# A change to a kernel

A Trainium2 kernel in raw Bass. Each change is traced through the code before it is run; then its result is given, and at the end why.

## The inputs

From the reference program:

~~~python
D_MODEL = 1024
BATCH = 1
SEQ = 512
DEPTH = 1
DEC_BATCH = 8
DEC_SEQ = 16
PAST_LEN = 512
CHUNK = 64
N_MEM = 256
EPS = 1e-6
GDN_HEADS = 4
GDN_DK = 128
GDN_DV = 128
GDN_CONV = 4
GDN_QK = GDN_HEADS * GDN_DK
GDN_V = GDN_HEADS * GDN_DV
GDN_CONV_DIM = 2 * GDN_QK + GDN_V
SC_DIM = 256
SC_GROUPS = 4
SC_CONV = 3
SB_HEADS = 4
SB_DH = 64
SB_W = SB_HEADS * SB_DH
SB_BLOCK = 128
D_MIX = GDN_V + SC_DIM + SB_W
IN_SIZES = (GDN_QK, GDN_QK, GDN_V, GDN_V, GDN_HEADS, GDN_HEADS,
            SC_DIM, SC_DIM, SC_DIM, SB_W, SB_W, SB_W)
D_IN = 2 * GDN_QK + 2 * GDN_V + 2 * GDN_HEADS + 3 * SC_DIM + 3 * SB_W
MEM_HEADS = 4
MEM_DH = 128
MEM_W = MEM_HEADS * MEM_DH
D_FF = 2816
FFN_CONV = 3
kernel_name = "hybrid_streaming_encoder_step"
F32 = jnp.float32
~~~

The reference program's inputs, by name, type and shape:

~~~text
x_prompt: float32 [1, 512, 1024]
x_sample: float32 [8, 16, 1024]
mem_prompt: float32 [1, 256, 1024]
state_gdn: float32 [1, 8, 4, 128, 128]
cache_gdn_conv: float32 [1, 8, 3, 1536]
cache_sc_conv: float32 [1, 8, 2, 256]
cache_sb_k: float32 [1, 8, 512, 4, 64]
cache_sb_v: float32 [1, 8, 512, 4, 64]
cache_mem_k: float32 [1, 8, 256, 4, 128]
cache_mem_v: float32 [1, 8, 256, 4, 128]
cache_ffn_conv: float32 [1, 8, 2, 2816]
norm_mix_g: float32 [1, 1024]
w_in: float32 [1, 1024, 3592]
gdn_conv_w: float32 [1, 4, 1536]
gdn_A_log: float32 [1, 4]
gdn_dt_bias: float32 [1, 4]
gdn_norm_g: float32 [1, 128]
sc_conv_w: float32 [1, 3, 256]
sc_norm_g: float32 [1, 256]
sb_norm_g: float32 [1, 256]
w_mix_out: float32 [1, 1024, 1024]
norm_mem_g: float32 [1, 1024]
mem_in_norm_g: float32 [1, 1024]
w_mq: float32 [1, 1024, 512]
w_mk: float32 [1, 1024, 512]
w_mv: float32 [1, 1024, 512]
mq_norm_g: float32 [1, 128]
mk_norm_g: float32 [1, 128]
w_mo: float32 [1, 512, 1024]
norm_ffn_g: float32 [1, 1024]
w_gate: float32 [1, 1024, 2816]
w_up: float32 [1, 1024, 2816]
ffn_conv_w: float32 [1, 3, 2816]
w_down: float32 [1, 2816, 1024]
~~~

## The kernel

This version passes the check below. Parts that the changes do not touch are left out, as marked.

~~~python
import concourse.bass as bass
from concourse import mybir
from contextlib import ExitStack
import math
F32 = mybir.dt.float32
F32R = mybir.dt.float32r
ALU = mybir.AluOpType
ACT = mybir.ActivationFunctionType
AX = mybir.AxisListType
P = 128
D_MODEL, SEQ, DEC_BATCH, DEC_SEQ, PAST_LEN = 1024, 512, 8, 16, 512
KD = D_MODEL // P
TOK = SEQ + DEC_BATCH * DEC_SEQ
PT = SEQ // P
NT = TOK // P
HALF = TOK // 2
N_MEM, EPS = 256, 1e-6
HEADS, DK = 4, 128
# ... lines 19 to 25 left out
CKCOL = SCOL + 3 * SC_DIM + SB_W
PAD = 3
RMAX = 14.0
RING = 6
# ... lines 30 to 36 stand in the diff
              ("dtb", 4), ("alog", 4))
LANE_AT = {}
LANES = 0
for _name, _n in LANE_SIZES:
# ... lines 41 to 43 left out
EARLY = 1152
ARENA = 16512
R0 = ARENA
R1 = R0 + NT * D_MODEL * 4
# ... lines 48 to 50 left out
CQ = R3 + 16 * TOK * 4
KT = CQ + 2 * TOK * 4
YB = KT + 2 * TOK * 4
TILE = 2048
# ... lines 55 to 60 left out
MEMV = R5 + NT * 2048 + 2 * TOK * 4 + HEADS * N_MEM * 4
def hybrid_step(nc, A, O):
    ctx = ExitStack()
    with ctx:
        at_r5 = [R5]
        def at(name, shape, offset, dt=F32):
            return nc.alloc_sbuf_tensor_at(name, shape, dt, offset=offset)
# ... lines 68 to 78 left out
        xres = at("xres", [P, NT, D_MODEL], R0)
# ... lines 80 to 82 left out
        scr = [at(f"scr{n}", [P, HEADS, P], R0 + 2048 * n) for n in range(10)]
        att_a = [at(f"att_a{n}", [P, 640], R0 + 5152 * n) for n in range(DEEP)]
        att_m = [at(f"att_m{n}", [P, 648], R0 + 5152 * n + 2560 if n < 3 else MEMV) for n in range(DEEP)]
# ... lines 86 to 89 left out
        SLOT = (EARLY, EARLY + 4096, EARLY + 8192, MEMV - 4096, RF, RF + 4096,
# ... lines 91 to 93 left out
        qbl = at("qbl", [P, 2, DEC_BATCH, 32], EARLY + 12288)
        ovs = [at(f"ovs{n}", [P, P], EARLY + 14336 + 512 * n) for n in range(2)]
        XT = [at(f"XT{n}", [P, HEADS, P], EARLY + TILE * n) for n in range(NT)]
        qkD = [at(f"qkD{n}", [P, HEADS, P], EARLY + TILE * (NT + n) if n < 2 else RF + TILE * (n - 2)) for n in range(NT)]
# ... lines 98 to 105 stand in the diff
        kmT = [at(f"kmT{n}", [P, HEADS, N_MEM], EARLY + 4096 * n if n < 3 else R5 + 3328 + 4096 * (n - 3) if n < 5
                  else R1 + 4096 * (n - 5)) for n in range(DEC_BATCH)]
        vmask = [at(f"vmask{n}", [P, DEC_BATCH, P], R5 + 4096 * n) for n in range(2)]
        apart_q, apart_w = [at("apart_q", [P, 2, HEADS, P], R1), at("apart_w", [P, 2, HEADS, P], R1 + 2 * TILE)]
        smp_vn, smp_o = [at(f"smp{n}", [P, HEADS, P], R1 + TILE * (4 + n)) for n in range(2)]
        rsrc = [[at(f"rsrc{n}{m}", [P, HEADS, P], CQ + TILE * (2 * n + m)) for m in range(2)] for n in range(2)]
        sqG = [at(f"sqG{n}", [P, TOK], CQ + TOK * 4 * n) for n in range(2)]
# ... lines 113 to 117 left out
        qdiag = [at(f"qdiag{n}", [P, HEADS, P], EARLY + TILE * n) for n in range(2)]
# ... lines 119 to 126 left out
        cq = at("cq", [P, 2, TOK], CQ)
        cq_odd = [at(f"cq_odd{n}", [P, SEQ], o) for n, o in enumerate((R0 + 18016, R3 + 38912))]
# ... lines 129 to 132 left out
        xhi = at("xhi", [P, KD, TOK], R0, F32R)
        xlo = at("xlo", [P, KD, TOK], R3 + KD * TOK * 4, F32R)
        SQX = (0, 1, 2, 1)
        mrow = [at(f"mrow{n}", [P, D_MODEL], CQ + 4096 * n) for n in range(2)]
# ... lines 137 to 150 left out
        pz = [at(f"pz{n}", [P, HEADS, 2, P], RF + 2 * TILE * n) for n in range(2)]
        act = at("act", [P, FT, TOK], R3)
        half_block = KD // 2
        S_HI = [EARLY + 5120 * n for n in range(3)] + [R0 + 14848]
        S_LO = [R5 + 3328 + 5120 * n for n in range(3)]
        shi = [at(f"shi{n}", [P, half_block, HALF], o, F32R) for n, o in enumerate(S_HI)]
        u1, u2, u3 = [at(f"u{n + 1}", [P, HALF], R5 + 3328 + 15360 + HALF * 4 * n) for n in range(3)]
        v1, v2, v3 = [at(f"v{n + 1}", [P, HALF], (RF + 3 * TILE, R0 + 12288, R0 + 13568)[n]) for n in range(3)]
        lead_hi, lead_lo = [at(f"lead_{n}", [P, LEAD, TOK], R0 + LEAD * TOK * 4 * i, F32R) for i, n in enumerate(("hi", "lo"))]
        first_hi, first_lo = [at(f"first_{n}", [P, FIRST, TOK], EARLY + FIRST * TOK * 4 * i, F32R) for i, n in enumerate(("hi", "lo"))]
# ... lines 161 to 163 left out
        w8pad = at("w8pad", [P, KD, 32], MEMV)
        memkT = keep("memkT", [P, HEADS, N_MEM])
        assert at_r5[0] == MEMV
# ... lines 167 to 169 left out
        LTb = [at(f"LTb{n}", [P, HEADS, BLOCK], at_cb + BT * n) for n in range(NT)]
        smp_v, smp_kb, smp_kd = [at(f"smp_{n}", [P, HEADS, P], o) for n, o in
                                 (("v", at_cb), ("kb", at_cb + 2688), ("kd", RF + 3 * TILE))]
# ... lines 173 to 180 left out
        lmask = keep("lmask", [P, LEVELS, P])
        at_ones = at_r5[0] - (5 + LEVELS) * P * 4
        T_AT = {"gate": (R0, R0 + 6144), "up": (RF, at_ones)}
# ... lines 184 to 186 left out
        S_LO.append(at_r5[0])
        slo = [at(f"slo{n}", [P, half_block, HALF], o, F32R) for n, o in enumerate(S_LO)]
        sraw = [at(f"sraw{n}", [P, half_block, HALF], o) for n, o in enumerate(S_LO)]
        xq = {(0, 0): at("xq11", [P, half_block, HALF], RF), (0, 1): at("xq12", [P, half_block, HALF], at_ones),
              (1, 0): at("xq21", [P, half_block, HALF], R3 + 51200), (1, 1): at("xq22", [P, half_block, HALF], R3 + 46080)}
        bident = keep("bident", [P, BLOCK])
# ... lines 193 to 230 left out
        bank = [ctx.enter_context(nc.psum_tensor(f"bank{b}", [P, 512], F32)) for b in range(8)]
        bank_full = [sem(f"bank_full{b}") for b in range(8)]
        bank_free = [sem(f"bank_free{b}") for b in range(8)]
        w_loaded = [sem(f"w_loaded{n}") for n in range(3)]
        s = {n: sem(n) for n in (
# ... lines 236 to 239 left out
            "lt_ready", "xt0_ready", "xb_ready", "xt_zero", "lb_ready", "lm_ready", "kd_ready", *[f"v_cache_loaded{n}" for n in range(DEC_BATCH)],
# ... lines 241 to 246 left out
        def flat(t):
            return t[:, :, :].rearrange("p a b -> p (a b)")
# ... lines 249 to 259 left out
        def last_level(i):
            return LEVELS - 2 if i < PT else SAMPLE_LEVELS - 1
        def half64(g):
            return slice(BLOCK * g, BLOCK * g + BLOCK)
        def packed(b):
            return bank[b][:, 0:HEADS * BLOCK].rearrange("p (a b) -> p a b", a=HEADS)
# ... lines 266 to 272 left out
        use = {}
        rings = {"all": tuple(range(8)), "main": (0, 1, 2, 3, 4, 5), "long": (6, 7), "bulk": (0, 1, 2), "woven": (3, 4, 5), "few": (0, 1), "cq": (5, 7, 0, 1), "out": (0, 1, 2, 3, 4), "sums": (5, 6, 7), "tail": (5, 6, 7, 0, 1, 2, 3, 4), "gdn": (2, 3, 4, 5, 6, 7)}
# ... lines 275 to 278 left out
        def filled(eng, key):
            b, n = use[key]
            eng.wait_ge(bank_full[b], n)
            return b
        def evacuated(eng, key):
            b, n = use[key]
            eng.wait_ge(bank_free[b], n)
        def on_dve(i):
            return i not in B_OUT[0]
# ... lines 288 to 309 left out
        def cols(w, c0, n=256):
            blocks.append((w[:, c0:c0 + n].rearrange("(k p) c -> p k c", p=P), KD, n))
            return len(blocks) - 1
        def rows(w, k0, nk, c0):
            blocks.append((w[k0 * P:(k0 + nk) * P, c0:c0 + 512].rearrange("(k p) c -> p k c", p=P), nk, 512))
# ... lines 315 to 321 left out
        B_OUT = [[rows(A["w_mix_out"], k, 4, 512 * h) for k in (4, 0)] for h in range(2)]
# ... lines 323 to 331 left out
        def wv(t, i):
            _, nk, n = blocks[i]
            if t is whi and i == B_GU[0][0]:
                return whi_gate[:, :].rearrange("p (k c) -> p k c", k=nk)
            return t[i % len(t)][:, 0:nk * n].rearrange("p (k c) -> p k c", k=nk)
        NI = 20
# ... lines 338 to 344 stand in the diff
        EVENTS = NI + 3
        FIRST_EVENT = 3
        EVENT_AT = {FIRST_EVENT + e * (len(UNITS) - 1 - FIRST_EVENT) // (EVENTS - 1): e for e in range(EVENTS)}
        assert len(EVENT_AT) == EVENTS
        SQUARE_AT = {u: c for c, u in enumerate((21, 22, 23, 24, 25, 26, 27, 28))}
# ... lines 350 to 356 stand in the diff
            T = nc.tensor
            def take(key, long=False, at=None):
                at = "long" if long else at or ring[0]
                b = rings[at][ring_at[at] % len(rings[at])]
                ring_at[at] += 1
                turns[b] += 1
                use[key] = (b, turns[b])
                if turns[b] > 1:
                    pe.wait_ge(bank_free[b], turns[b] - 1)
                return b
            def done(ins, key):
                ins.then_inc(bank_full[use[key][0]], 1)
# ... lines 369 to 372 left out
            def across(name, i, hi, lo, cs=(0, 1), ready=lambda c, k: None):
                lo_cut(pe, i)
                wh, wl = wv(whi, i), wv(wlo, i)
                for c in cs:
                    keys = [(name, c, h) for h in range(2)]
                    bs = [take(k) for k in keys]
                    for k in range(KD):
                        ready(c, k)
                        for w, parts in ((wh, (hi, lo)), (wl, (hi,))):
                            for h in range(2):
                                for a in parts:
                                    ins = T.matmul(bank[bs[h]][:, 0:HALF], w[:, k, c * P:(c + 1) * P],
                                                   a[:, k, h * HALF:(h + 1) * HALF],
                                                   start=(k == 0 and w is wh and a is hi),
                                                   stop=(k == KD - 1 and w is wl))
                                if k == KD - 1 and w is wl:
                                    done(ins, keys[h])
                ends[i] = ("bank", keys[1])
            def across_half(name, i, h):
# ... lines 392 to 394 left out
                for c in range(2):
# ... lines 396 to 399 left out
                        T.matmul(o, wh[:, k, cs], hhi[:, k, hs], start=(k == 0), stop=False)
                        T.matmul(o, wh[:, k, cs], hlo[:, k, hs], start=False, stop=False)
                        ins = T.matmul(o, wl[:, k, cs], hhi[:, k, hs], start=False, stop=(k == KD - 1))
# ... lines 403 to 424 stand in the diff
                nk = sum(blocks[i][1] for i in blks)
                k = 0
                for i in blks:
                    cut(pe, i)
                    wh, wl = wv(whi, i), wv(wlo, i)
                    for kk in range(blocks[i][1]):
                        if ready:
                            ready(half, k)
                        hi, lo = left(half, k)
# ... lines 434 to 447 left out
            def rows_tiles(name, half, blks, left, ts):
# ... lines 449 to 451 left out
                for i in blks:
# ... lines 453 to 455 left out
                    for b, t in zip(bs, ts):
                        tt = slice(t * P, (t + 1) * P)
                        for kk in range(blocks[i][1]):
                            hi, lo = left(half, k + kk)
# ... lines 460 to 514 left out
            def values_of_pair(n0, n1, hp, i):
# ... lines 516 to 519 left out
                for j in range(i + 1):
                    for h2, n in enumerate((n0, n1)):
# ... lines 522 to 608 left out
            def turn_keys():
                for t in range(NT):
                    evacuated(pe, ("ck", 0, t))
                for hp in range(2):
                    for g, ts in enumerate(((0, 1, 2, 3), (4,))):
                        b = take(("kT", hp, g))
                        for j, t in enumerate(ts):
                            ins = T.transpose(bank[b][:, j * P:(j + 1) * P], ckv[:, t, hp * P:(hp + 1) * P], ident[:, :])
                        done(ins, ("kT", hp, g))
            def square_sums():
                pe.wait_ge(s["consts"], 1)
                bs = [take(("l2", h)) for h in range(2)]
                for part in range(2):
                    pe.wait_ge(s["sq_ready"], 4 * part + 4)
                    for h in range(2):
# ... lines 624 to 626 left out
                        if part == 1:
                            done(ins, ("l2", h))
            def norm_columns():
                for h in range(2):
                    evacuated(pe, ("l2", h))
# ... lines 632 to 637 left out
            for u, (name, i, c, h) in enumerate(UNITS):
                unit(name, i, c, h)
# ... lines 640 to 646 left out
                if u not in EVENT_AT:
                    continue
# ... lines 649 to 653 left out
                if turned is not None:
                    turn_probs(turned)
                if back is not None and is_sample(back):
                    turn_values(back)
                if valued is not None:
                    values(valued)
                if scored is not None:
                    scores(scored)
            ring[0] = "gdn"
            def decay_rows(i):
                b = take(("gcol", i))
                T.matmul(bank[b][:, 0:4], (uptri if i < PT else up16)[:, :], gdec[:, i, :], start=True, stop=True)
                if i == PT:
                    T.matmul(bank[b][:, 8:8 + HEADS * DEC_BATCH], ones[:, :], flat(gown), start=True, stop=True)
# ... lines 668 to 671 left out
                done(T.matmul(bank[b][:, :], ones[:, :], flat(rsrc[i % 2][0]), start=True, stop=True), ("grow", i))
# ... lines 673 to 680 left out
            def beta_rows(i):
                pe.wait_ge(s["beta_src"], i + 1)
                b = take(("brow", i))
                done(T.matmul(bank[b][:, :], ones[:, :], flat(rsrc[i % 2][1]), start=True, stop=True), ("brow", i))
            for n in range(4):
                fill()
            pe.wait_ge(s["gates"], 1)
            decay_rows(0)
            for i in range(NT):
                if i > 0:
                    fill()
                else:
                    key_products(0)
                if i + 1 < NT:
                    decay_rows(i + 1)
                if i > 0:
# ... lines 697 to 710 stand in the diff
                    b = take((name, i))
# ... lines 712 to 730 stand in the diff
                b = take(("X", LEVELS - 2, i))
# ... lines 732 to 746 stand in the diff
                for h in range(HEADS):
                    ins = T.matmul(packed(b)[upper, h, :], Xb[i][lower, h, :], XT[i][lower, h, lower], start=True, stop=True)
                done(ins, ("dX", LEVELS - 1, i))
            def w_part(i):
                evacuated(pe, ("dX", (LEVELS if i < PT else SAMPLE_LEVELS) - 1, i))
# ... lines 752 to 754 left out
                for h in range(HEADS):
                    ins = T.matmul(bank[b][:, h * P:(h + 1) * P], kb[:, h, :], XT[i][:, h, :], start=True, stop=True)
# ... lines 757 to 763 left out
            def by_sample(b, h, left):
                for b2 in range(2):
                    for p in range(DEC_BATCH // 2):
                        r = slice(32 * p, 32 * p + 32)
                        ins = T.matmul(bank[b][r, h * P:(h + 1) * P], left[:, b2, h, r], stS[:, 2 * p + b2, h, :],
                                       start=False, stop=(b2 == 1), skip_group_check=True)
                return ins
            def sample_new():
# ... lines 772 to 775 left out
                for h in range(HEADS):
                    T.matmul(bank[b][:, h * P:(h + 1) * P], XT[PT][:, h, :], smp_v[:, h, :], start=(h == 0), stop=False,
# ... lines 778 to 807 left out
            turn_vk(1)
            for i in range(PT):
# ... lines 810 to 815 left out
                for h in range(HEADS):
                    o = bank[b][:, h * P:(h + 1) * P]
                    ins = T.matmul(o, XT[i][:, h, :], scr[i % 2][:, h, :], start=True, stop=(i == 0))
# ... lines 819 to 838 left out
                if i + 2 < PT:
                    turn_vk(i + 2)
# ... lines 841 to 859 left out
            down("out", 0, B_OUT[0], left_y, NT, ready_y)
            ring[0] = "tail"
            rows_tiles("out", 1, B_OUT[1], left_y, (0, 1))
            for n in range(2, NT):
                rows_tiles("out", 1, B_OUT[1], left_y, (n,))
# ... lines 865 to 1072 left out
        def _(sp):
# ... lines 1074 to 1095 left out
            for i in range(3, B_OUT[0][0]):
# ... lines 1097 to 1127 left out
            for i in B_OUT[0]:
# ... lines 1129 to 1132 left out
            load_w(B_OUT[1][0])
# ... lines 1134 to 1145 left out
            load_w(B_OUT[1][1])
# ... lines 1147 to 1203 left out
        def _(pool):
# ... lines 1205 to 1211 left out
            upper, lower = half64(0), half64(1)
# ... lines 1213 to 1215 left out
            sel(out=ident[:, :], in_=ident[:, :], compare_op=ALU.not_equal, fill=1.0, base=0, pattern=[[-1, P]],
                channel_multiplier=1).then_inc(s["ident_ready"], 1)
            def cut_lo(i):
                pool.wait_ge(s["w_hi_ready"], i + 1)
                G.tensor_tensor(wv(wlo, i), wv(wraw, i), wv(whi, i).bitcast(F32), ALU.subtract)\
# ... lines 1221 to 1241 left out
            sel(out=uptri[:, :], in_=ones[:, :], compare_op=ALU.is_ge, fill=0.0, base=0, pattern=[[1, P]],
                channel_multiplier=-1)
            sel(out=own8[:, :], in_=own8[:, :], compare_op=ALU.is_ge, fill=0.0, base=0, pattern=[[-DEC_SEQ, DEC_BATCH]],
# ... lines 1245 to 1247 left out
            link(sel(out=s16, in_=s16, compare_op=ALU.is_ge, fill=0.0, base=0, pattern=grid, channel_multiplier=1))
            link(sel(out=s16, in_=s16, compare_op=ALU.is_ge, fill=0.0, base=DEC_SEQ - 1,
                     pattern=[[DEC_SEQ, DEC_BATCH], [0, DEC_SEQ]], channel_multiplier=-1))
            s64 = same64[:, :].rearrange("p (a b) -> p a b", a=2)
            link(sel(out=s64, in_=s64, compare_op=ALU.is_ge, fill=0.0, base=0, pattern=[[-64, 2], [0, 64]],
                     channel_multiplier=1))
            link(sel(out=s64, in_=s64, compare_op=ALU.is_ge, fill=0.0, base=63, pattern=[[64, 2], [0, 64]],
                     channel_multiplier=-1))
            sel(out=own8[:, :], in_=own8[:, :], compare_op=ALU.is_ge, fill=0.0, base=DEC_SEQ - 1,
# ... lines 1257 to 1260 left out
            for l in range(1, LEVELS):
# ... lines 1262 to 1264 left out
                ins = sel(out=v, in_=u, compare_op=ALU.is_ge, fill=0.0, base=0, pattern=[[-m, P // m], [0, m]],
# ... lines 1266 to 1268 left out
            for l in range(LEVELS):
                up = lmask[:, l + 1, :] if l < LEVELS - 1 else uptri[:, :]
                link(G.tensor_tensor(lmask[:, l, :], up, lmask[:, l, :], ALU.subtract))
            link(G.tensor_copy(lmask[lower, 0:LEVELS - 1, upper], lmask[lower, 0:LEVELS - 1, lower]))
            link(G.tensor_copy(bident[upper, :], ident[upper, upper]))
            link(G.tensor_copy(bident[lower, :], ident[lower, lower]))
            link(G.tensor_tensor(newi[:, 0:P], same16[:, :], up16[:, :], ALU.subtract))
# ... lines 1276 to 1281 left out
            for n in past:
                evacuated(pool, ("z", n, 0))
                for t, v in ((att_a, 0.0), (att_m, 1.0)):
                    own = t[n % DEEP][:, 512:640]
                    ins = sel(out=own, in_=own, compare_op=ALU.is_ge, fill=v, base=-1, pattern=[[-1, P]], channel_multiplier=1)
# ... lines 1287 to 1293 left out
            def level_mask(n):
                l, i = LM_ORDER[n]
                if n >= LM_RING:
                    filled(pool, ("Y",) + LM_ORDER[n - LM_RING])
                G.tensor_tensor(lmb[n % LM_RING][:, :, :], LTb[i][:, :, :], spread(lmask[:, l, upper], 1, [P, HEADS, BLOCK]),
                                ALU.mult).then_inc(s["lm_ready"], 1)
# ... lines 1300 to 1309 left out
            for i in range(NT):
                if i + 1 < NT:
                    decays(i + 1)
                pool.wait_ge(s["lb_ready"], i + 1)
                link(G.tensor_tensor(XTb[i][:, :, :], LTb[i][:, :, :], spread(lmask[:, 0, upper], 1, [P, HEADS, BLOCK]), ALU.mult))
                G.tensor_tensor(XTb[i][:, :, :], spread(bident[:, :], 1, [P, HEADS, BLOCK]), XTb[i][:, :, :], ALU.subtract)\
# ... lines 1316 to 1324 stand in the diff
                        ins = G.memset(XT[j][:, :, :], 0.0)
                    ins.then_inc(s["xt_zero"], 1)
            passed(pool, B_SB)
            G.memset(apart_w[:, :, :, :], 0.0)
            G.memset(apart_q[:, :, :, :], 0.0).then_inc(s["apart_zero"], 1)
            for i in B_OUT[0]:
# ... lines 1331 to 1337 left out
            for n, f in enumerate(GN):
# ... lines 1339 to 1341 left out
                G.tensor_tensor(mxlo[:, f, :], mixed(f), mxhi[:, f, :].bitcast(F32), ALU.subtract)\
# ... lines 1343 to 1353 left out
            def weight_sums(kind, j):
# ... lines 1355 to 1358 left out
                G.tensor_tensor(t[:, 0], corner(w, 0, 1), corner(w, 0, 0), ALU.subtract)
                G.tensor_tensor(corner(w, 0, 1), corner(w, 1, 1), corner(w, 0, 1), ALU.subtract).then_inc(s["traw_" + kind], 1)
                pool.wait_ge(s["traw_" + kind], 2 * seventh(kind, j) - 1)
                link(G.tensor_tensor(t[:, 1], corner(w, 1, 1), t[:, 0], ALU.subtract))
                G.tensor_tensor(t[:, 2], corner(w, 1, 0), t[:, 1], ALU.subtract).then_inc(s["traw_" + kind], 1)
# ... lines 1364 to 1368 left out
        def _(act_e):
# ... lines 1370 to 1376 left out
            def cut_hi(i):
                e.wait_ge(w_loaded[i % 3], 16 * (i // 3 + 1))
                if i == B_GU[0][0]:
                    filled(e, ("ms", PT, 1))
                elif i >= 2:
                    passed(e, i - 2)
                kind, j = SEVEN_BLOCKS.get(i, (None, 0))
                if kind:
                    e.wait_ge(s["traw_" + kind], 2 * seventh(kind, j) - 1)
                V(wv(whi, i), wv(wraw, i), ACT.Copy).then_inc(s["w_hi_ready"], 1)
                if kind:
                    e.wait_ge(s["traw_" + kind], 2 * seventh(kind, j))
                    V(thi[kind][:, :, :, :], traw[kind][:, :, :, :], ACT.Copy).then_inc(s["thi_" + kind], 1)
# ... lines 1390 to 1416 left out
            cut_hi(1)
            token_square(2)
            token_square(3)
            cut_hi(B_CQ)
# ... lines 1421 to 1462 left out
            def sb_in(n):
# ... lines 1464 to 1471 left out
                for g, (c0, c1) in enumerate(((640 - w, 640),) if kind == "p" else ((0, 512), (512, 640))):
# ... lines 1473 to 1488 left out
            cut_hi(B_SC)
# ... lines 1490 to 1502 left out
            def keys_out():
                for hp in range(2):
                    for g, (c0, w) in enumerate(((0, SEQ), (SEQ, P))):
# ... lines 1506 to 1524 left out
            for u, (name, i, c, h) in enumerate(UNITS):
                if c == 0 and h == 0:
                    cut_hi(i + 1)
                key, ct = (name, c, h), (u - 8) // 2
                scored, turned, valued, back = items_at(EVENT_AT[u]) if u in EVENT_AT else (None,) * 4
                if turned is not None:
                    sb_turned(turned)
                if valued is not None and is_sample(valued):
# ... lines 1533 to 1543 left out
                if scored is not None:
# ... lines 1545 to 1554 left out
                if u == SUMS_AT:
                    to_sbuf(sumrow, [("l2", h) for h in range(2)])
            cut_hi(B_Z[1])
# ... lines 1558 to 1586 left out
            def blocks_out(i):
                e.wait_ge(s["lt_ready"], i + 1)
                for g in range(2):
                    ins = V(LTb[i][half64(g), :, :], LT[i][half64(g), :, half64(g)], ACT.Copy)
                ins.then_inc(s["lb_ready"], 1)
            for i in range(NT):
# ... lines 1593 to 1606 left out
                if i + 2 < NT:
                    decay_source(i + 2)
                z_out(3 + i)
                if i >= 1:
# ... lines 1611 to 1627 stand in the diff
                V(Xb[i][upper, :, :], packed(b)[upper, :, :], ACT.Copy).then_inc(bank_free[b], 1)
            for i in range(PT):
                b = filled(e, ("Y", LEVELS - 1, i))
                V(Xb[i][lower, :, :], packed(b)[lower, :, :], ACT.Copy, scale=-1.0).then_inc(bank_free[b], 1)
# ... lines 1632 to 1663 left out
            cut_hi(B_OUT[0][1])
# ... lines 1665 to 1681 left out
            for n in range(4, 8):
                group_rms(n)
                y_hi(n)
                if n == 5:
                    cut_hi(B_OUT[1][0])
# ... lines 1687 to 1693 left out
            cut_hi(B_OUT[1][1])
# ... lines 1695 to 1698 left out
            for n in range(NT):
                if n == PT:
                    cut_hi(B_MK[0])
                    cut_hi(B_MK[1])
# ... lines 1703 to 1706 left out
            cut_hi(B_MQ[0])
            cut_hi(B_MQ[1])
# ... lines 1709 to 1722 left out
            cut_hi(B_MV[0])
# ... lines 1724 to 1729 left out
            cut_hi(B_MV[1])
# ... lines 1731 to 1735 left out
            cut_hi(B_MO[0][0])
# ... lines 1737 to 1765 left out
            for i in range(NT):
# ... lines 1767 to 1774 left out
                if i == 1:
                    cut_hi(B_MO[1][0])
                if i >= 3:
                    square_rows(i - 3, 12, "mo", junk3)
                if i == 3:
                    cut_hi(B_GU[0][0])
# ... lines 1781 to 1789 left out
            cut_hi(27)
# ... lines 1791 to 1802 left out
            def first_tap(ct):
# ... lines 1804 to 1806 left out
                first = PAD - 2
                V(fcst[:, ct, 0:2], t[:, PAD + SEQ - 2:PAD + SEQ], ACT.Copy)
                V(fcst[:, ct, 2:].rearrange("p (b t) -> p b t", b=DEC_BATCH), conv_s(t)[:, :, PAD + DEC_SEQ - 2:], ACT.Copy)
                V(out[:, 0:SEQ], t[:, first:first + SEQ], ACT.Copy, scale=w)
                V(out[:, SEQ:TOK].rearrange("p (b t) -> p b t", b=DEC_BATCH), conv_s(t)[:, :, first:first + DEC_SEQ],
# ... lines 1812 to 1815 left out
            for j in range(FT // 2):
# ... lines 1817 to 1821 left out
                if j > 0:
                    cut_hi(gu_block("up", j))
                for c in range(2):
                    ct = 2 * j + c
                    if j in SEVEN["gate"]:
                        first_tap(ct)
                        continue
# ... lines 1829 to 1843 left out
                cut_hi(28 + 2 * j)
# ... lines 1845 to 1866 left out
        def _(dve):
# ... lines 1868 to 1873 left out
            def cut_lo(i):
# ... lines 1875 to 1878 left out
                V.tensor_tensor(wv(wlo, i), wv(wraw, i), wv(whi, i).bitcast(F32), ALU.subtract)\
# ... lines 1880 to 1882 left out
            def lo_part(kind, n, hi, lo):
                for g in range(2):
                    lo_part.count += 1
                    dve.wait_ge(s["h_hi_ready"], lo_part.count)
                    b, _ = use[(kind, n, g)]
                    V.tensor_tensor(lo[:, 4 * g:4 * g + 4], quad(b), hi[:, 4 * g:4 * g + 4].bitcast(F32), ALU.subtract)\
# ... lines 1889 to 1893 left out
            def hidden_lo(k):
                dve.wait_ge(s["hhi_ready"], k + 1)
                V.tensor_tensor(hlo[:, k, :], xT[:, k, :], hhi[:, k, :].bitcast(F32), ALU.subtract).then_inc(s["hlo_ready"], 1)
            def token_lo(k):
                dve.wait_ge(s["xhi_ready"], k + 1)
                V.scalar_tensor_tensor(out=xlo[:, k, :], in0=xT[:, k, :], scalar=gains[:, 0, k:k + 1],
                                       in1=xhi[:, k, :].bitcast(F32), op0=ALU.mult, op1=ALU.subtract).then_inc(s["xlo_ready"], 1)
# ... lines 1901 to 1909 left out
            first = BLK // 2
            dve.wait_ge(s["w_first"], 16)
            link(V.tensor_copy(whi[0][:, 0:first], wraw[0][:, 0:first]))
            V.tensor_tensor(wlo[0][:, 0:first], wraw[0][:, 0:first], whi[0][:, 0:first].bitcast(F32), ALU.subtract)\
# ... lines 1914 to 1918 left out
            V.tensor_tensor(wlo[0][:, first:BLK], wraw[0][:, first:BLK], whi[0][:, first:BLK].bitcast(F32), ALU.subtract)\
# ... lines 1920 to 1953 left out
            def conv(t, out, w, taps, state, npads, taken=None):
                first = PAD + 1 - taps
# ... lines 1956 to 1963 left out
                for k in range(1 if taken else 0, taps):
                    a, bb = t[:, first + k:first + k + SEQ], ts[:, :, first + k:first + k + DEC_SEQ]
# ... lines 1966 to 2007 left out
            def gate_yb(c, h):
                b = filled(dve, ("sB", c, h))
                hs = slice(h * HALF, (h + 1) * HALF)
                V.tensor_tensor(yb[:, c, hs], yb[:, c, hs], bank[b][:, 0:HALF], ALU.mult).then_inc(bank_free[b], 1)
# ... lines 2012 to 2040 left out
            def log_norms():
                evacuated(dve, ("norms", 0))
                link(V.tensor_tensor(ratio[:, :, :], lnr[:, :, :, 1], lnr[:, :, :, 0], ALU.subtract))
# ... lines 2044 to 2048 left out
            for u, (name, i, c, h) in enumerate(UNITS):
# ... lines 2050 to 2052 left out
                if u == 1:
                    b = filled(dve, ("gates", 2))
                    V.tensor_copy(flat(gba), bank[b][:, 0:8 * NT]).then_inc(bank_free[b], 1)
# ... lines 2056 to 2077 left out
            def decay_part(i):
                b = filled(dve, ("gcol", i))
                link(V.tensor_tensor(gcs[:, i, 0, :], bank[b][:, 0:4], lnr[:, i, :, 1], ALU.subtract))
                V.tensor_tensor(gcs[:, i, 3, :], bank[b][:, 0:4], lnr[:, i, :, 1], ALU.add)
                V.tensor_tensor(gcs[:, i, 2, :], bank[b][:, 4:8], gcs[:, i, 0, :], ALU.subtract)
                if i < PT:
                    ins = V.tensor_copy(gcs[:, i, 1, :], bank[b][:, 4:8])
                else:
                    ins = V.tensor_copy(flat(etotS), bank[b][:, 8:8 + HEADS * DEC_BATCH])
                ins.then_inc(bank_free[b], 1)
                b = filled(dve, ("grow", i))
                if i >= 2:
                    dve.wait_ge(s["dtu_ready"], i - 1)
                for h in range(HEADS):
# ... lines 2092 to 2097 stand in the diff
                if i + 1 < NT:
                    decay_part(i + 1)
                dve.wait_ge(s["small_exp"], i + 1)
                V.tensor_tensor(bege[:, i, :], bege[:, i, :], beta[:, i, :], ALU.mult)
# ... lines 2102 to 2110 left out
                b = filled(dve, ("brow", i))
                V.tensor_tensor(LT[i][:, :, :], LT[i][:, :, :], quad(b), ALU.mult).then_inc(bank_free[b], 1)
                evacuated(dve, ("grow", i))
                er = scr[6 + i % 2]
# ... lines 2115 to 2120 stand in the diff
                if 2 <= i < PT:
                    filled(dve, ("dS", i - 2))
                V.tensor_tensor(slots[0][:, :, :], quad(b), spread(beta[:, i, :], 2, [P, HEADS, P]), ALU.mult)\
                    .then_inc(bank_free[b], 1)
                b = filled(dve, ("Kt", i))
                V.tensor_tensor(slots[1][:, :, :], quad(b), spread(bege[:, i, :], 2, [P, HEADS, P]), ALU.mult)\
# ... lines 2127 to 2154 stand in the diff
            for i in range(PT):
                b = filled(dve, ("dX", LEVELS - 1, i))
                V.tensor_copy(XT[i][half64(0), :, half64(1)], packed(b)[half64(0), :, :]).then_inc(bank_free[b], 1)
# ... lines 2158 to 2209 left out
            for h in range(HEADS):
# ... lines 2211 to 2213 left out
                if h == 1:
                    cut_lo(B_OUT[1][0])
# ... lines 2216 to 2230 left out
            for n in range(NT):
                add_res("out", 0, n)
                if n == 2:
                    cut_lo(B_OUT[1][1])
            dve.wait_ge(s["gm_loaded"], 16)
            dve.wait_ge(s["mem_hi"], 1)
            for k in range(KD):
                ins = V.scalar_tensor_tensor(out=mlo[:, k, :], in0=memT[:, k, :], scalar=gains[:, 1, k:k + 1],
                                             in1=mhi[:, k, :].bitcast(F32), op0=ALU.mult, op1=ALU.subtract)
# ... lines 2240 to 2281 left out
            def om_part(i):
                dve.wait_ge(s["om_hi"], i + 1)
                b, _ = use[("om", i)]
                c = slice(i * P, (i + 1) * P)
                V.tensor_tensor(omlo[:, :, c], quad(b), omhi[:, :, c].bitcast(F32), ALU.subtract).then_inc(bank_free[b], 1)
# ... lines 2287 to 2342 left out
            def act_lo(n):
# ... lines 2344 to 2346 left out
                V.tensor_tensor(lo, act[:, k, :], hi.bitcast(F32), ALU.subtract).then_inc(s["alo_ready"], 1)
            def token_sums():
# ... lines 2349 to 2359 left out
                V.tensor_tensor(raw[2], x(0, 0), x(1, 0), ALU.subtract)
                link(V.tensor_tensor(raw[1], raw[0], x(0, 0), ALU.subtract))
                V.tensor_tensor(raw[3], x(0, 1), raw[1], ALU.subtract).then_inc(s["s_raw"], 4)
            def token_sums_lo():
                for n in range(4):
                    dve.wait_ge(s["s_hi"], n + 1)
                    V.tensor_tensor(slo[n][:, :, :], sraw[n][:, :, :], shi[n][:, :, :].bitcast(F32), ALU.subtract)\
                        .then_inc(s["s_lo"], 1)
            def weight_sums(kind, j):
# ... lines 2369 to 2374 left out
                V.tensor_tensor(t[:, 0], corner(w, 0, 1), corner(w, 0, 0), ALU.subtract)
                V.tensor_tensor(corner(w, 0, 1), corner(w, 1, 1), corner(w, 0, 1), ALU.subtract).then_inc(s["traw_" + kind], 1)
                dve.wait_ge(s["traw_" + kind], 2 * seventh(kind, j) - 1)
                link(V.tensor_tensor(t[:, 1], corner(w, 1, 1), t[:, 0], ALU.subtract))
                V.tensor_tensor(t[:, 2], corner(w, 1, 0), t[:, 1], ALU.subtract).then_inc(s["traw_" + kind], 1)
# ... lines 2380 to 2523 left out
def kernel(**inputs):
# ... lines 2525 to 2531 left out
    for name, a in given.items():
        arrays[f"in_{name}"] = _np.ascontiguousarray(a)
        A[name] = nc.dram_tensor(f"in_{name}", a.shape, F32, kind="ExternalInput").ap()
# ... lines 2535 to 2539 left out
    for name, first in (("gdn_conv", 3), ("sc_conv", 2), ("ffn_conv", 2)):
# ... lines 2541 to 2544 left out
~~~

## The check

Each version is built for the chip and then run in the instruction-level simulator with its race detector on. The run must end, and the outputs must be finite and agree with the reference within bounds. A version can fail by a data race, a semaphore race, a deadlock, NaN or inf, wrong values, a read of memory that it has not written, or a refusal by the build. The simulator fills memory that was never written with NaN and refuses most reads of bytes that still belong to an earlier tile.

## Change 1, to the kernel above

~~~diff
--- before.py
+++ after.py
@@ -30,7 +30,7 @@
 BLK = 2048
 LEVELS = 7
 BLOCK = 64
-LM_RING = 10
+LM_RING = 12
 X_PARTS = 4
 SAMPLE_LEVELS = 4
 LANE_SIZES = (("w8", 64), ("cacheT", 288), ("cacheS", 32), ("gmk", 128), ("gcw", 48), ("scw", 6), ("gout", 8), ("gmq", 1),
@@ -98,8 +98,8 @@
         LT = [at(f"LT{n}", [P, HEADS, P], R5 + TILE * n) for n in range(NT)]
         BT = TILE // 2
         XTb = [at(f"XTb{n}", [P, HEADS, BLOCK], R0 + TILE * (1, 1, 3, 3, 5)[n] + BT * (n % 2)) for n in range(NT)]
-        Xb = [at(f"Xb{n}", [P, HEADS, BLOCK], R0 + TILE * (7, 7, 9, 9, 5)[n] + BT * (n % 2 if n < PT else 1)) for n in range(NT)]
-        lmb = [at(f"lmb{n}", [P, HEADS, BLOCK], CQ + BT * ((n + 8) % LM_RING)) for n in range(LM_RING)]
+        Xb = [at(f"Xb{n}", [P, HEADS, BLOCK], MEMV - 4096 + BT * n if n < PT else R0 + TILE * 5 + BT) for n in range(NT)]
+        lmb = [at(f"lmb{n}", [P, HEADS, BLOCK], MEMV + BT * n if n < PT else CQ + BT * (n - PT)) for n in range(LM_RING)]
         stS = at("stS", [P, DEC_BATCH, HEADS, P], R1 + 20480)
         stP = [at(f"stP{n}", [P, HEADS, P], R1 + 20480 + 16384 + 2048 * n) for n in range(2)]
         mkraw = [at(f"mkraw{n}", [P, 2, 512], R1 + 12288 + 4096 * n if n < 7 else EARLY) for n in range(DEC_BATCH)]
@@ -338,7 +338,6 @@
         SB_ITEMS = [("p", h, i) for i in range(PT) for h in (0, 1)] + [("s", p, None) for p in range(4)] \
             + [("p", h, i) for i in reversed(range(PT)) for h in (2, 3)]
         N_S = 2 * PT
-        TILES_AT = [list(range(NT)) if l < SAMPLE_LEVELS else list(range(PT)) for l in range(LEVELS)]
         GN = (4, 5, 6, 7, 0, 1, 2, 3)
         UNITS = [(name, i, c, h) for name, i in [("sC", B_SC), ("sx", B_SX)] + [(("qkv", n), b) for n, b in enumerate(B_QKV)]
                  for c in range(2) for h in range(2)]
@@ -350,7 +349,10 @@
         SUMS_AT = 29
         FILL = [(("z", n), b, c, h) for n, b in enumerate(B_Z) for c in range(2) for h in range(2)] \
             + [("sB", B_SB, c, h) for c in range(2) for h in range(2)]
-        LM_ORDER = [(l, i) for l in range(1, LEVELS - 1) for i in TILES_AT[l]]
+        LM_ORDER = [(l, i) if i < PT else (l - 1, i) for l in range(1, LEVELS - 1)
+                    for i in (range(NT) if 1 < l <= SAMPLE_LEVELS else range(PT))]
+        LAG = 2
+        HALF_FILLS = (1, 7, 12, 17)
         block = ctx.enter_context(nc.Block())
         @block.tensor
         def _(pe):
@@ -403,22 +405,31 @@
                     done(ins, (name, c, h))
                 if h == 1:
                     ends[i] = ("bank", (name, 1, 1))
-            def unit(name, i, c, h, at="bulk"):
-                if c == 0 and h == 0:
+            def unit(name, i, c, h, at="bulk", ks=range(KD)):
+                if c == 0 and h == 0 and ks[0] == 0:
                     lo_cut(pe, i)
                 wh, wl = wv(whi, i), wv(wlo, i)
                 hs, cs = slice(h * HALF, (h + 1) * HALF), slice(c * P, (c + 1) * P)
-                o = bank[take((name, c, h), at=at)][:, 0:HALF]
-                for k in range(KD):
+                o = bank[take((name, c, h), at=at) if ks[0] == 0 else use[name, c, h][0]][:, 0:HALF]
+                for k in ks:
                     T.matmul(o, wh[:, k, cs], hhi[:, k, hs], start=(k == 0), stop=False)
                     T.matmul(o, wh[:, k, cs], hlo[:, k, hs], start=False, stop=False)
                     ins = T.matmul(o, wl[:, k, cs], hhi[:, k, hs], start=False, stop=(k == KD - 1))
+                if ks[-1] < KD - 1:
+                    return
                 done(ins, (name, c, h))
                 if c == 1 and h == 1:
                     ends[i] = ("bank", (name, c, h))
             fills = iter(FILL)
             def fill():
                 unit(*next(fills), at="few")
+            halved = []
+            def half_fill():
+                if not halved:
+                    halved.append(next(fills))
+                    unit(*halved[0], at="few", ks=range(KD // 2))
+                else:
+                    unit(*halved.pop(), at="few", ks=range(KD // 2, KD))
             def down(name, half, blks, left, tiles, ready=None, behind=lambda i: None, cut=lo_cut):
                 keys = [(name, half, t) for t in range(tiles)]
                 bs = [take(k) for k in keys]
@@ -697,14 +708,31 @@
                     key_products(i)
                 beta_rows(i)
             fill()
-            fill()
             pe.wait_ge(s["silu_done"], 12)
-            def by_block(b, left, right):
+            def level_products(n):
+                y = dx = None
+                if n < len(LM_ORDER):
+                    l, i = LM_ORDER[n]
+                    pe.wait_ge(s["lm_ready"], n + 1)
+                    pe.wait_ge(s["xb_ready"], n + 1)
+                    y = packed(take(("Y", l, i)))
+                if n >= LAG:
+                    l2, i2 = LM_ORDER[n - LAG]
+                    evacuated(pe, ("Y", l2, i2))
+                    dx = packed(take(("dX", l2, i2)))
                 for h in range(HEADS):
-                    for g in range(2):
-                        ins = T.matmul(packed(b)[half64(g), h, :], left[half64(g), h, :], right[half64(g), h, :],
-                                       start=True, stop=True)
-                return ins
+                    if y is not None:
+                        for g in range(2):
+                            last_y = T.matmul(y[half64(1 - g), h, :], lmb[n % LM_RING][half64(g), h, :],
+                                              Xb[i][half64(g), h, :], start=True, stop=True)
+                        if h == HEADS - 1:
+                            done(last_y, ("Y", l, i))
+                    if dx is not None:
+                        for g in range(2):
+                            last_dx = T.matmul(dx[half64(g), h, :], Xb[i2][half64(g), h, :], XTb[i2][half64(g), h, :],
+                                               start=True, stop=True)
+                        if h == HEADS - 1:
+                            done(last_dx, ("dX", l2, i2))
             def turn_vk(i):
                 tt = slice(i * P, (i + 1) * P)
                 for name, f0 in (("Vt", 8), ("Kt", 4)):
@@ -712,19 +740,12 @@
                     for h in range(HEADS):
                         ins = T.transpose(bank[b][:, h * P:(h + 1) * P], qkvz[:, f0 + h, tt], ident[:, :])
                     done(ins, (name, i))
-            for l in range(1, LEVELS - 1):
-                for i in TILES_AT[l]:
-                    n = LM_ORDER.index((l, i))
-                    pe.wait_ge(s["lm_ready"], n + 1)
-                    pe.wait_ge(s["xb_ready"], n + 1)
-                    b = take(("Y", l, i))
-                    done(by_block(b, lmb[n % LM_RING], Xb[i]), ("Y", l, i))
-                if l == 1:
-                    fill()
-                for i in TILES_AT[l]:
-                    evacuated(pe, ("Y", l, i))
-                    b = take(("dX", l, i))
-                    done(by_block(b, Xb[i], XTb[i]), ("dX", l, i))
+            for n in range(len(LM_ORDER) + LAG):
+                level_products(n)
+                if n in HALF_FILLS:
+                    half_fill()
+            turn_vk(PT)
+            fill()
             upper, lower = half64(0), half64(1)
             for i in range(PT):
                 evacuated(pe, ("dX", LEVELS - 2, i))
@@ -732,15 +753,13 @@
                 for h in range(HEADS):
                     ins = T.transpose(packed(b)[upper, h, :], XT[i][upper, h, upper], ident[upper, upper])
                 done(ins, ("X", LEVELS - 2, i))
-            turn_vk(PT)
-            fill()
+            turn_vk(0)
             for i in range(PT):
                 evacuated(pe, ("X", LEVELS - 2, i))
                 b = take(("Y", LEVELS - 1, i))
                 for h in range(HEADS):
                     ins = T.matmul(packed(b)[lower, h, :], LT[i][upper, h, lower], Xb[i][upper, h, :], start=True, stop=True)
                 done(ins, ("Y", LEVELS - 1, i))
-            turn_vk(0)
             for i in range(PT):
                 evacuated(pe, ("Y", LEVELS - 1, i))
                 b = take(("dX", LEVELS - 1, i))
@@ -1316,9 +1335,9 @@
                     .then_inc(s["xt0_ready"], 1)
                 if i + 2 < NT:
                     beta_source(i + 2)
-                if i < 2:
+                if i < PT:
                     level_mask(i)
-            for n in range(2, len(LM_ORDER)):
+            for n in range(PT, len(LM_ORDER)):
                 level_mask(n)
                 if n == LM_RING - 1:
                     for j in range(NT):
@@ -1611,17 +1630,17 @@
                     blocks_out(i - 1)
                 if i == 3:
                     cut_hi(B_SB)
+            cut_hi(B_OUT[0][0])
             blocks_out(PT)
+            for l, i in LM_ORDER:
+                b = filled(e, ("Y", l, i))
+                for g in range(2):
+                    ins = V(Xb[i][half64(g), :, :], packed(b)[half64(1 - g), :, :], ACT.Copy)
+                ins.then_inc(bank_free[b], 1)
             evacuated(e, (("z", 1), 1, 1))
             for j in range(4):
                 V(qkvz[:, 12 + j, :], qkvz[:, 12 + j, :], ACT.Silu)
             e.preload_act_table_set(LN_EXP)
-            for l in range(1, LEVELS - 1):
-                for i in TILES_AT[l]:
-                    b = filled(e, ("Y", l, i))
-                    V(Xb[i][:, :, :], packed(b), ACT.Copy).then_inc(bank_free[b], 1)
-                if l == 4:
-                    cut_hi(B_OUT[0][0])
             upper, lower = half64(0), half64(1)
             for i in range(PT):
                 b = filled(e, ("X", LEVELS - 2, i))
@@ -2092,6 +2111,10 @@
                     ins = V.tensor_scalar(scr[4 + i % 2][:, h, :], bank[b][:, h * P:(h + 1) * P], gcs[:, i, 0, h:h + 1], RMAX,
                                           ALU.subtract, ALU.min)
                 ins.then_inc(s["dif_ready"], 1)
+            def turn_blocks(i, first=True):
+                if first:
+                    dve.wait_ge(s["xt0_ready"], i + 1)
+                V.transpose(flat(Xb[i]), flat(XTb[i])).then_inc(s["xb_ready"], 1)
             decay_part(0)
             for i in range(NT):
                 tt = slice(i * P, (i + 1) * P)
@@ -2115,6 +2138,8 @@
                 V.tensor_tensor(qkvz[:, 0:HEADS, tt], qkvz[:, 0:HEADS, tt], er[:, :, :], ALU.mult).then_inc(s["lt_ready"], 1)
                 if i == 3:
                     cut_lo(B_SB)
+                if i >= 1:
+                    turn_blocks(i - 1)
             def vk_part(i):
                 b = filled(dve, ("Vt", i))
                 slots = (smp_v, smp_kb, smp_kd) if i == PT else (scr[i % 2], scr[2 + i % 2], scr[4 + i % 2])
@@ -2127,28 +2152,25 @@
                     .then_inc(s["kd_ready"], 1)
                 V.tensor_tensor(slots[2][:, :, :], quad(b), spread(kdec[:, i, :], 2, [P, HEADS, P]), ALU.mult)\
                     .then_inc(bank_free[b], 1)
-            def turn_blocks(i):
-                V.transpose(flat(Xb[i]), flat(XTb[i])).then_inc(s["xb_ready"], 1)
-            for i in range(NT):
-                dve.wait_ge(s["xt0_ready"], i + 1)
-                turn_blocks(i)
             gate_yb(0, 0)
-            gate_yb(0, 1)
-            for l in range(1, LEVELS - 1):
-                if l == 1:
+            for n, (l, i) in enumerate(LM_ORDER):
+                if n == PT:
+                    turn_blocks(PT)
+                if n == 8:
+                    gate_yb(0, 1)
+                if n == 18:
                     gate_yb(1, 0)
-                for i in TILES_AT[l]:
-                    b = filled(dve, ("dX", l, i))
-                    if l < last_level(i):
-                        V.tensor_tensor(XTb[i][:, :, :], XTb[i][:, :, :], packed(b), ALU.subtract).then_inc(bank_free[b], 1)
-                        evacuated(dve, ("dX", l, i))
-                        turn_blocks(i)
-                        continue
-                    dve.wait_ge(s["xt_zero"], 1)
-                    for g in range(2):
-                        ins = V.tensor_tensor(XT[i][half64(g), :, half64(g)], XTb[i][half64(g), :, :], packed(b)[half64(g), :, :],
-                                              ALU.subtract)
-                    ins.then_inc(bank_free[b], 1)
+                b = filled(dve, ("dX", l, i))
+                if l < last_level(i):
+                    V.tensor_tensor(XTb[i][:, :, :], XTb[i][:, :, :], packed(b), ALU.subtract).then_inc(bank_free[b], 1)
+                    evacuated(dve, ("dX", l, i))
+                    turn_blocks(i, first=False)
+                    continue
+                dve.wait_ge(s["xt_zero"], 1)
+                for g in range(2):
+                    ins = V.tensor_tensor(XT[i][half64(g), :, half64(g)], XTb[i][half64(g), :, :], packed(b)[half64(g), :, :],
+                                          ALU.subtract)
+                ins.then_inc(bank_free[b], 1)
             vk_part(PT)
             gate_yb(1, 1)
             vk_part(0)
~~~

### Trace

1. Hunks in order.
   - `LM_RING` 10 to 12.
   - `Xb[0..3]` to `MEMV - 4096 + BT*n`, `Xb[4]` to `R0 + TILE*5 + BT`. `lmb[0..3]` to `MEMV + BT*n`, `lmb[4..11]` to `CQ + BT*(n-4)`.
   - `TILES_AT` dropped. New `LM_ORDER`, `LAG = 2`, `HALF_FILLS`.
   - PE: `unit` gains `ks`; `half_fill`; two `fill()` calls removed; `level_products` replaces `by_block`; `turn_vk(PT)` and `turn_vk(0)` moved.
   - Pool: masks 0..3 in the tile loop; XT memset now at n = 11.
   - ACT: `cut_hi(B_OUT[0][0])` before `blocks_out(PT)`, Silus after the levels, Y copies shift by 64 partitions.
   - DVE: `turn_blocks` in the tile loop; a single loop over `LM_ORDER`; `gate_yb` calls moved.

2. `LM_ORDER`. l=1 gives (1,0..3), n=0..3. l=2 gives (2,0..3),(1,4), n=4..8. l=3 gives (3,0..3),(2,4), n=9..13. l=4 gives (4,0..3),(3,4), n=14..18. l=5 gives (5,0..3), n=19..22. That is 23 products. The old list was 15 + 8 = 23 as well, and the sample tile gets levels 1, 2, 3, with `last_level(4)` = 3. Nothing is missing.

3. Does `xb_ready >= n+1` mean the right tile? The DVE loop turns tiles 0..3, counts 1..4, for n=0..3. DVE n=0..3 turns them again, counts 5..8, for n=4..7. At n == 4, `turn_blocks(PT)` comes first, count 9, and n=8 is (1,4). DVE n=4..8 gives 10..14 for n=9..13; n=9..13 gives 15..19 for n=14..18; n=14..17 gives 20..23 for n=19..22. n=18 and n=19..22 are last levels without a turn. Every count matches its tile.

4. Can PE wait for ever? Step 4 needs DVE n=0, whose dX is issued at step 2. Step 8 needs DVE past n=3, whose dX is issued at step 5. Step 13 needs DVE n=8, issued at step 10, behind `gate_yb(0, 1)`, whose fill ends after step 7. Step 22 needs DVE n=17, issued at step 19. Each need lies behind PE's position.

5. Banks. Ring "gdn" has 2..7. From step 3 on, Y(n) reuses Y(n-3)'s bank, freed by ACT, and dX(n-2) reuses dX(n-5)'s, freed by DVE. At the tail dX(21) takes Y(20)'s bank and dX(22) takes dX(18)'s; DVE n=18 first runs `gate_yb(1, 0)`, whose fill ended after step 17. `turn_vk(PT)` takes Y(21)'s and dX(19)'s banks. The four X transposes follow. `turn_vk(0)` takes the Vt/Kt banks of PT, freed by `vk_part(PT)`. Y of level 6 takes the X banks. dX of level 6 starts on Vt(0)'s bank, freed by `vk_part(0)`, which DVE runs before those dX. No circle.

6. Fills. FILL has 8 + 4 = 12. Used: 4 before the loop, 4 in it, 1 after, 2 in halves (1/7 and 12/17), 1 after `turn_vk(PT)`: 12. Does splitting break the sum? The first half runs k=0..3 with start at k=0; the second takes `use[name, c, h][0]`, k=4..7, and only that one calls `done`. No other take from banks 0 and 1 lies between, and the level products are on 2..7, so no `first_mm` clears those bits (the Trainium skill's PSUM page: the clear covers only the output's bank and quadrants). Fill 11 needs `gate_yb(0, 0)`, before the DVE level loop; fill 12 needs `gate_yb(0, 1)`, at n=8. `lo_cut` is skipped only for later pieces of the block.

7. The level matmuls. Y writes `y[half64(1 - g)]` from rows `half64(g)`; dX writes `dx[half64(g)]`. Do different row tiles meet in one bank and quadrant? In the Y bank g=0 writes partitions 64-127 and g=1 writes 0-63; dX keeps its halves apart in another bank. The PSUM page's collision is per bank and quadrant, so it is avoided. `done(last_y)` hangs on the last Y matmul, and the TensorE page says matmuls complete in program order. At n=23 and 24 `y` is None and neither `l` nor `i` is used.

8. Does the swap come back right? ACT copies `packed(b)[half64(1 - g)]` to `Xb[i][half64(g)]`: g=0's product sits in the lower half and lands in the upper. Values are as before. Both operands start at 0 or 64, and PSUM to SBUF is open to ScalarE. The bank is freed after the second copy, and PE reads Xb for dX only after `evacuated`. DVE overwrites Xb only after `filled` on that dX.

9. Addresses. lmb 0..3 cover MEMV to MEMV+4096, Xb 0..3 cover MEMV-4096 to MEMV: adjacent, not overlapping. `memkT` ends at MEMV, so Xb lies exactly on its 4096 bytes; its projections come after the out blocks. The earlier occupants, SLOT entry 3, `att_m[3]` and `w8pad`, belong to the unit phase or come before it. Is their last use ordered before the writes? Pool reaches `level_mask(0)` behind `lb_ready`, ACT, `lt_ready` and DVE's `filled` on `brow`, which PE issues after the units. `at_cb` is in left-out lines, so where LTb lies against MEMV is not shown.

10. lmb 4..11 end at CQ+8192 and cover `rsrc`. Pool writes them after its tile loop, past `lb_ready` 5, so PE finished `beta_rows(4)`. Masks 12..22 wait for Y(n-12), the reader of the slot. Masks 4..11 need no wait. The memset runs at n=11 and DVE needs `xt_zero` at n=18. `Xb[4]` uses the second half of scr5, `XTb[4]` the first; both are written after tile 3's decays.

11. DVE's early turns: at the end of iteration i, `xt0_ready >= i` needs ACT's `blocks_out(i-1)` in iteration i, behind `z_out(3+i)`, i.e. PE's fill at the start of iteration i. DVE has already taken `brow(i)`, issued later by PE. Pool's `decays(i)` comes before that XTb, and its inputs come from DVE iteration i-1. It closes on the printed part.

12. ACT: does the early `cut_hi(B_OUT[0][0])` block? `passed(e, i - 2)` points, if the blocks are consecutive, to z block 1, finished by fill 8 in PE iteration 4, before anything that needs `blocks_out(PT)`. SP's lines before that load are left out. The late Silus touch `qkvz[12..15]`, which no level product, vk transpose or q scaling reads, and precede ACT's X copies. Copy stands in every table set, so the levels need no load.

13. Weighing: counts, banks, fills and halves agree. The riskiest new access is Xb and lmb at MEMV-4096 and MEMV, written inside the tile loop; the `lb_ready`/`xt0_ready` waits close it against the unit phase. The left-out SP and `at_cb` lines remain as residue. The forecast is a pass.

Verdict before the run: it passes the check (chance of passing: 79 in 100).

### Result

The version passed the check.

## Why change 1 passed

A near version failed with a data race:

~~~text
RaceCondition: Single-core race (core 0)
WRITE(lmb2_120) without proper synchronization with prior op READ(rsrc00_153) which is PE instruction #1504, but this WRITE is only synchronized with PE instructions through #1500.
Prior Instruction I-2071 :  PE Matmult wait:S[bank_free2]>=15 out=[dt.float32@bank2_set:[[512, 128], [1, 512]]] in=[dt.float32@rsrc00_153_set:[[512, 128], [1, 512]], dt.float32@ones_258_set:[[128, 128], [1, 128]]] start_tensor_calc=True stop_tensor_calc=True tile_size=(128, 128) tile_position=(0, 0)  update:S[bank_full2]++1
[cut]
~~~

From that version to this one:

~~~diff
--- before.py
+++ after.py
@@ -31,5 +31,5 @@
 LEVELS = 7
 BLOCK = 64
-LM_RING = 10
+LM_RING = 12
 X_PARTS = 4
 SAMPLE_LEVELS = 4
@@ -100,5 +100,5 @@
         XTb = [at(f"XTb{n}", [P, HEADS, BLOCK], R0 + TILE * (1, 1, 3, 3, 5)[n] + BT * (n % 2)) for n in range(NT)]
         Xb = [at(f"Xb{n}", [P, HEADS, BLOCK], MEMV - 4096 + BT * n if n < PT else R0 + TILE * 5 + BT) for n in range(NT)]
-        lmb = [at(f"lmb{n}", [P, HEADS, BLOCK], CQ + BT * ((n + 8) % LM_RING)) for n in range(LM_RING)]
+        lmb = [at(f"lmb{n}", [P, HEADS, BLOCK], MEMV + BT * n if n < PT else CQ + BT * (n - PT)) for n in range(LM_RING)]
         stS = at("stS", [P, DEC_BATCH, HEADS, P], R1 + 20480)
         stP = [at(f"stP{n}", [P, HEADS, P], R1 + 20480 + 16384 + 2048 * n) for n in range(2)]
~~~

The easiest break is in where the level masks live while the tile loop still runs. Pool now writes masks 0 to 3 inside that loop, and `rsrc` fills CQ to CQ+8192, read by PE in `done(T.matmul(bank[b][:, :], ones[:, :], flat(rsrc[i % 2][0])`.

The line that holds is `MEMV + BT * n if n < PT else CQ + BT * (n - PT)`. The four early masks cover MEMV to MEMV+4096, off `rsrc`. Masks 4 to 11 cover CQ to CQ+8192, but Pool writes them only after its loop, past `pool.wait_ge(s["lb_ready"], i + 1)` with value 5. That count follows `lt_ready` 5 and DVE's use of `brow` of tile 4, whose matmul is itself PE's last printed read of `rsrc`, issued after the `grow` product of tile 4. The TensorE page says matmuls complete in program order.

The near version used `CQ + BT * ((n + 8) % LM_RING)` with a ring of 10. Masks 0 and 1 lay at CQ+8192 and CQ+9216, clear of `rsrc`, but mask 2 lay at CQ+0, on `rsrc[0][0]`. The message names that pair: WRITE(lmb2_120) against READ(rsrc00_153) by PE instruction #1504, with order only through #1500. The read is likely the `grow` product of tile 4. The rule comes from the message: a write needs order with a prior read of the same bytes.

The trace in hindsight. The forecast was right. Step 10 decided it: masks 4 to 11 touch `rsrc` only past `lb_ready` 5. Step 9 placed the first four at MEMV.

Step 5 is false in "From step 3 on, Y(n) reuses Y(n-3)'s bank": in takes from the ring of six, Y(3) does not take Y(0)'s bank; Y(4) does, dX(2) takes Y(1)'s, and the stated pattern holds from step 5. Those banks are still freed by ACT's copies, so the finding stands.

Step 9 left `at_cb` against MEMV open, and step 12 assumed consecutive blocks and unprinted SP lines. The pass settles these for the checker only; the chip was not run.

To carry over. When buffer writes move earlier, into a loop that still reads other tensors at the same addresses, compute each slot's byte range and find, for each overlapping slot, the wait that covers the last read.
